# PSUM bank pooling and re-timed output-projection work beside the attention loop

A Trainium2 kernel in Tile, reviewed for correctness before it was run.

## The reference

~~~python
import math
import jax, jax.numpy as jnp
from jax import lax
import numpy as np
D_MODEL = 1024
BATCH = 1
SEQ = 1024
DEPTH = 1
CTX_LEN = 256
GRID_W = 64
MLA_HEADS = 8
NOPE_DIM = 64
ROPE_DIM = 32
V_DIM = 64
QK_DIM = NOPE_DIM + ROPE_DIM
Q_LORA = 256
KV_LORA = 128
MLA_WIDTH = MLA_HEADS * V_DIM
F_GROUPS = 4
F_GROUP_DIM = 128
F_WIDTH = F_GROUPS * F_GROUP_DIM
D_MIX = MLA_WIDTH + F_WIDTH
IN_SPLITS = (Q_LORA, KV_LORA, ROPE_DIM, MLA_WIDTH, F_WIDTH, F_WIDTH)
D_IN = sum(IN_SPLITS)
ROPE_BASE = 10000.0
Q_BLOCK = 128
LN_EPS = 1e-6
DEEPNORM_ALPHA = (2.0 * DEPTH) ** 0.25
DEEPNORM_BETA = (8.0 * DEPTH) ** -0.25
kernel_name = "hybrid_mla_fnet_prefix_block"
def _layer_norm(x, g=None, b=None):
    xf = x.astype(jnp.float32)
    mu = jnp.mean(xf, axis=-1, keepdims=True)
    var = jnp.mean(jnp.square(xf - mu), axis=-1, keepdims=True)
    y = (xf - mu) * lax.rsqrt(var + LN_EPS)
    if g is not None:
        y = y * g.astype(jnp.float32) + b.astype(jnp.float32)
    return y.astype(x.dtype)
def _rms_norm(x, g):
    xf = x.astype(jnp.float32)
    y = xf * lax.rsqrt(jnp.mean(jnp.square(xf), axis=-1, keepdims=True) + LN_EPS)
    return (y * g.astype(jnp.float32)).astype(x.dtype)
def _modulation(cvec, w_ada, b_ada):
    m = jax.nn.silu(cvec) @ w_ada + b_ada
    return jnp.split(m, 3, axis=-1)
def _axial_rope_tables(n_tokens, dtype):
    n_rows = n_tokens // GRID_W
    rows, cols = jnp.meshgrid(jnp.arange(n_rows), jnp.arange(GRID_W), indexing="ij")
    rows = rows.reshape(-1).astype(jnp.float32)
    cols = cols.reshape(-1).astype(jnp.float32)
    axis_dim = ROPE_DIM // 2
    inv_freq = ROPE_BASE ** (-jnp.arange(0, axis_dim, 2, dtype=jnp.float32) / axis_dim)
    ang = jnp.concatenate([rows[:, None] * inv_freq, cols[:, None] * inv_freq], axis=-1)
    ang = jnp.concatenate([ang, ang], axis=-1)
    return jnp.cos(ang).astype(dtype), jnp.sin(ang).astype(dtype)
def _apply_rope(x, cos, sin):
    half = x.shape[-1] // 2
    rot = jnp.concatenate([-x[..., half:], x[..., :half]], axis=-1)
    return x * cos + rot * sin
def _split_proj(h, w_in, b_in):
    proj = h @ w_in + b_in
    idx = [int(v) for v in np.cumsum(IN_SPLITS)[:-1]]
    return jnp.split(proj, idx, axis=-1)
def _mla_q(q_lat, q_norm_g, w_q_up):
    b, t, _ = q_lat.shape
    q = (_rms_norm(q_lat, q_norm_g) @ w_q_up).reshape(b, t, MLA_HEADS, QK_DIM)
    return q[..., :NOPE_DIM], q[..., NOPE_DIM:]
def _mla_kv(c_kv, kv_norm_g, w_kv_up):
    b, t, _ = c_kv.shape
    kv = (_rms_norm(c_kv, kv_norm_g) @ w_kv_up).reshape(b, t, MLA_HEADS, NOPE_DIM + V_DIM)
    return kv[..., :NOPE_DIM], kv[..., NOPE_DIM:]
def _assemble_k(k_nope, k_rope):
    b, t, h, _ = k_nope.shape
    return jnp.concatenate([k_nope, jnp.broadcast_to(k_rope[:, :, None, :], (b, t, h, ROPE_DIM))], axis=-1)
def _softmax_attend(q, k, v):
    s = jnp.einsum("bqhd,bkhd->bhqk", q, k).astype(jnp.float32) * (1.0 / math.sqrt(QK_DIM))
    p = jax.nn.softmax(s, axis=-1).astype(v.dtype)
    return jnp.einsum("bhqk,bkhv->bqhv", p, v)
def _latent_attention(q, k_lat, v_lat, k_ctx, v_ctx):
    b, s, h, d = q.shape
    k = jnp.concatenate([k_ctx, k_lat], axis=1)
    v = jnp.concatenate([v_ctx, v_lat], axis=1)
    qb = q.reshape(b, s // Q_BLOCK, Q_BLOCK, h, d).transpose(1, 0, 2, 3, 4)
    o = lax.map(lambda qi: _softmax_attend(qi, k, v), qb)
    return o.transpose(1, 0, 2, 3, 4).reshape(b, s, h * V_DIM)
def _fourier_mix(u, w_fourier, b_fourier):
    b, t, _ = u.shape
    ug = u.reshape(b, t, F_GROUPS, F_GROUP_DIM).astype(jnp.float32)
    z = jnp.fft.fft2(ug, axes=(1, 3), norm="ortho").real.astype(u.dtype).reshape(b, t, F_WIDTH)
    return z @ w_fourier + b_fourier
def _merge_out(attn, four, g_mla, g_f, w_out, b_out):
    y = jnp.concatenate([attn * jax.nn.silu(g_mla), four * jax.nn.silu(g_f)], axis=-1)
    return y @ w_out + b_out
def setup_inputs(seed: int = 0) -> dict:
    key = jax.random.key(seed)
    ks = jax.random.split(key, 20)
    f32 = jnp.float32
    nrm = lambda k, shape, s: jax.random.normal(k, shape, f32) * s
    return {
        "x": nrm(ks[0], (BATCH, SEQ, D_MODEL), 1.0),
        "c": nrm(ks[1], (BATCH, D_MODEL), 1.0),
        "ctx": nrm(ks[2], (BATCH, CTX_LEN, D_MODEL), 1.0),
        "c_ctx": nrm(ks[3], (D_MODEL,), 1.0),
        "w_ada": nrm(ks[4], (DEPTH, D_MODEL, 3 * D_MODEL), 0.5 * D_MODEL ** -0.5),
        "b_ada": nrm(ks[5], (DEPTH, 3 * D_MODEL), 0.02),
        "w_in": nrm(ks[6], (DEPTH, D_MODEL, D_IN), D_MODEL ** -0.5),
        "b_in": nrm(ks[7], (DEPTH, D_IN), 0.02),
        "q_norm_g": 1.0 + nrm(ks[8], (DEPTH, Q_LORA), 0.02),
        "w_q_up": nrm(ks[9], (DEPTH, Q_LORA, MLA_HEADS * QK_DIM), Q_LORA ** -0.5),
        "kv_norm_g": 1.0 + nrm(ks[10], (DEPTH, KV_LORA), 0.02),
        "w_kv_up": nrm(ks[11], (DEPTH, KV_LORA, MLA_HEADS * (NOPE_DIM + V_DIM)), KV_LORA ** -0.5),
        "w_fourier": nrm(ks[12], (DEPTH, F_WIDTH, F_WIDTH), F_WIDTH ** -0.5),
        "b_fourier": nrm(ks[13], (DEPTH, F_WIDTH), 0.02),
        "w_out": nrm(ks[14], (DEPTH, D_MIX, D_MODEL), DEEPNORM_BETA * D_MIX ** -0.5),
        "b_out": nrm(ks[15], (DEPTH, D_MODEL), 0.02),
        "post_ln_g": 1.0 + nrm(ks[16], (DEPTH, D_MODEL), 0.02),
        "post_ln_b": nrm(ks[17], (DEPTH, D_MODEL), 0.02),
    }
def reference(x, c, ctx, c_ctx, w_ada, b_ada, w_in, b_in, q_norm_g, w_q_up, kv_norm_g,
              w_kv_up, w_fourier, b_fourier, w_out, b_out, post_ln_g, post_ln_b):
    seq = x.shape[1]
    cos, sin = _axial_rope_tables(seq, x.dtype)
    cos_q, sin_q = cos[None, :, None, :], sin[None, :, None, :]
    cos_k, sin_k = cos[None], sin[None]
    for l in range(DEPTH):
        shift_x, scale_x, gate_x = _modulation(c, w_ada[l], b_ada[l])
        shift_c, scale_c, gate_c = _modulation(c_ctx, w_ada[l], b_ada[l])
        h_c = _layer_norm(ctx) * (1.0 + scale_c) + shift_c
        qlat_c, ckv_c, krope_c, gmla_c, fin_c, gf_c = _split_proj(h_c, w_in[l], b_in[l])
        knope_c, v_c = _mla_kv(ckv_c, kv_norm_g[l], w_kv_up[l])
        k_c = _assemble_k(knope_c, krope_c)
        h_x = _layer_norm(x) * (1.0 + scale_x[:, None, :]) + shift_x[:, None, :]
        qlat_x, ckv_x, krope_x, gmla_x, fin_x, gf_x = _split_proj(h_x, w_in[l], b_in[l])
        qnope_x, qrope_x = _mla_q(qlat_x, q_norm_g[l], w_q_up[l])
        q_x = jnp.concatenate([qnope_x, _apply_rope(qrope_x, cos_q, sin_q)], axis=-1)
        knope_x, v_x = _mla_kv(ckv_x, kv_norm_g[l], w_kv_up[l])
        k_x = _assemble_k(knope_x, _apply_rope(krope_x, cos_k, sin_k))
        attn_x = _latent_attention(q_x, k_x, v_x, k_c, v_c)
        four_x = _fourier_mix(fin_x, w_fourier[l], b_fourier[l])
        y_x = _merge_out(attn_x, four_x, gmla_x, gf_x, w_out[l], b_out[l])
        x_new = _layer_norm(DEEPNORM_ALPHA * x + gate_x[:, None, :] * y_x, post_ln_g[l], post_ln_b[l])
        if l + 1 < DEPTH:
            qnope_c, qrope_c = _mla_q(qlat_c, q_norm_g[l], w_q_up[l])
            q_c = jnp.concatenate([qnope_c, qrope_c], axis=-1)
            b, t, _ = ctx.shape
            attn_c = _softmax_attend(q_c, k_c, v_c).reshape(b, t, MLA_WIDTH)
            four_c = _fourier_mix(fin_c, w_fourier[l], b_fourier[l])
            y_c = _merge_out(attn_c, four_c, gmla_c, gf_c, w_out[l], b_out[l])
            ctx = _layer_norm(DEEPNORM_ALPHA * ctx + gate_c * y_c, post_ln_g[l], post_ln_b[l])
        x = x_new
    return x
_drawn_inputs = setup_inputs
def setup_inputs(seed=0):
    import zlib
    import numpy as np
    out = dict(_drawn_inputs(seed))
    spreads = {}
    factors = {'ctx': 8.0,
     'c_ctx': 8.0,
     'b_ada': 8.0,
     'b_in': 8.0,
     'q_norm_g': 8.0,
     'w_q_up': 8.0,
     'kv_norm_g': 8.0,
     'w_kv_up': 3.114,
     'b_fourier': 64.0,
     'b_out': 22.193,
     'post_ln_g': 7.963,
     'post_ln_b': 8.226}
    for name, (base, spread) in spreads.items():
        noise = np.random.default_rng([zlib.crc32(name.encode()), seed]).standard_normal(out[name].shape)
        drawn = base * np.exp(spread * noise) if base else spread * noise
        out[name] = __import__('jax').numpy.asarray(drawn.astype(out[name].dtype))
    for name, factor in factors.items():
        out[name] = (out[name] * factor).astype(out[name].dtype)
    return out
~~~

## The kernel before

This version passed the check below.

Parts that the change does not touch are left out, as marked.

~~~python
import math
from contextlib import ExitStack
import numpy as np
import concourse.bass as bass
import concourse.tile as tile
from concourse import mybir
from concourse.masks import make_identity
from concourse._compat import with_exitstack
F32 = mybir.dt.float32
F32R = mybir.dt.float32r
F16 = mybir.dt.float16
BF16 = mybir.dt.bfloat16
I32 = mybir.dt.int32
AF = mybir.ActivationFunctionType
ALU = mybir.AluOpType
AX = mybir.AxisListType
ET = mybir.EngineType
PSUM = bass.MemoryType.PSUM
P = 128
D = 1024
T = 1024
TC = 256
HEADS = 8
QK = 96
EPS = 1e-6
ALPHA = 2.0 ** 0.25
SCALE = 1.0 / math.sqrt(QK)
NU4 = int('30')
PVT = '1' == '1'
RP = '0' == '1'
MAN = 'PVAGS'
ON_PE = {(30, 1), (31, 0), (31, 1)}
KCUT = ((0, 1, 2, 3), (4, 5, 6, 7), (8, 9))
SEQ = "h0' s S0b f ga S0a P0 S1a P1 S1c S0c m0 l0' gv S1b c0 x1' h1' t0 Ra m1 Rv x0 c1 t1 l1' f ga gv".split()
PVL = eval('[[0,1,2,3,4],[5,6,7,8,9]]')
TABP = eval('(("to", 0),)')
HI_CUTS = (((0, 1280, 'a'),), ((0, 1280, 'a'),))
LO_CUTS = (((0, 1280, 'p'),), ((0, 1280, 'p'),))
RBE = 'p'
GME = 'p'
LAST = {30: "oe h0' S0b S0a P0 S1a P1 S1c S0c m0 l0' S1b c0 x1' T1a' T1b' t0 U1a' T1c' Ra m1 Rv x0 c1 t1 U1b' U1c'".split(),
# ... lines 42 to 44 left out
SEQ_S = "h0' S0b f ga S0a P0 S1a P1 S1c S0c m0 s l0' gv S1b c0 x1' h1' t0 Ra m1 Rv x0 c1 t1 s l1' f ga gv".split()
SEQ_O = "h0' S0b f ga S0a P0 S1a P1 S1c S0c m0 oe s l0' gv S1b c0 x1' h1' o t0 Ra m1 Rv x0 c1 t1 s l1' f ga gv oe o".split()
for _n in range(18, 22):
    LAST[_n] = SEQ_S
for _n in range(22, 30):
    LAST[_n] = SEQ_O
for _n in (22, 23):
    LAST[_n] = SEQ_O[:-1]
LAST[28] = SEQ_O + ["o"]
BESIDE = (3, 4, 5, 6, 7)
LOADS = {17: ((0, 0),), 20: ((1, 0),), 28: ((0, 1),), 29: ((1, 1),)}
STEPS = {18: (("w", 0, 0), ("m", 4), ("m", 5)), 21: (("w", 1, 0), ("m", 6), ("m", 7)), 29: (("w", 0, 1),)}
INSIDE = ((0, 31, 32), (1, 31, 33))
NHI = int('8')
EB = int('3')
FT = eval("{'k': [-1, 0, 1], 'q': [1, 2], 'r': 4, 'p': [6, 7], 'v': [13, 15, 15, 16, 17], 'g': 33}")
ETB = int('3')
LAG = int('2')
EHB = int('3')
BP = False
BQ = {"0": False, "1": True, "v": "v"}['0']
BV = False
BACC = {'dynamic_dma_scratch_size': int('1024')}
LIFT = 15.0 * math.log(2.0)
@with_exitstack
def tile_hybrid_block(ctx: ExitStack, tc: tile.TileContext, a, out, dbg=None):
    nc = tc.nc
    const = ctx.enter_context(tc.tile_pool(name="const", bufs=1))
    big = ctx.enter_context(tc.tile_pool(name="big", bufs=NU4))
    small = ctx.enter_context(tc.tile_pool(name="small", bufs=2))
    def u4(shape, dt, name):
        return big.tile(shape, dt, tag="u4", name=name)
    def u5(shape, dt, name):
        return pools["e"].tile(shape, dt, tag="E", name=name, bufs=EB)
    pools = {}
    def tr(name, tag="tr"):
        return pools["tr"].tile([P, 512], F32, tag=tag, name=name, bufs=NBANKS[tag])
    def pv_bank(name):
        return tr(name, "pv")
    def split(hi, lo, src, eng=None):
        nc.gpsimd.tensor_scalar(out=hi, in0=src, scalar1=1.0, scalar2=0.0, op0=ALU.mult, op1=ALU.add)
        (eng or nc.vector).tensor_tensor(out=lo, in0=src, in1=hi.bitcast(F32), op=ALU.subtract)
    NBANKS = {"tr": 3}
    rest = []
    def hi_v(hi, lo, src):
        nc.vector.tensor_scalar(out=hi, in0=src, scalar1=1.0, scalar2=0.0, op0=ALU.mult, op1=ALU.add)
        rest.append((hi, lo, src))
    def lo_v():
        hi, lo, src = rest.pop()
        nc.vector.tensor_tensor(out=lo, in0=src, in1=hi.bitcast(F32), op=ALU.subtract)
    def value(hi):
        return hi.bitcast(F32) if hi.dtype == F32R else hi
    def split_ps(hi, lo, ps, scale=None):
        if scale is None:
            nc.scalar.activation(out=hi, in_=ps, func=AF.Copy)
            nc.vector.tensor_tensor(out=lo, in0=ps, in1=value(hi), op=ALU.subtract)
        else:
            nc.scalar.activation(out=hi, in_=ps, func=AF.Copy, scale=scale)
            nc.vector.scalar_tensor_tensor(out=lo, in0=ps, scalar=scale, in1=value(hi),
                                           op0=ALU.mult, op1=ALU.subtract)
    def rsqrt(y, v, n):
        hv = small.tile([P, n], F32, tag="rs_v", name="rs_v")
        t = small.tile([P, n], F32, tag="rs_t", name="rs_t")
# ... lines 108 to 116 left out
    def ln_stats(mv, xt):
        st = small.tile([P, 2, 6], F32, tag="bn", name="bn")
# ... lines 119 to 124 left out
    def mm3(ps, pairs, start=True):
        n = len(pairs)
        for i, (sh, sl, mh, ml) in enumerate(pairs):
            nc.tensor.matmul(ps, lhsT=sh, rhs=mh, start=(start and i == 0), stop=False)
            nc.tensor.matmul(ps, lhsT=sh, rhs=ml, start=False, stop=False)
            nc.tensor.matmul(ps, lhsT=sl, rhs=mh, start=False, stop=(i == n - 1))
    cols = const.tile([P, 51], F32, name="cols")
    nc.sync.dma_start(out=cols, in_=a["cols"])
    cc, bada, bfm, qg, kg, bfo = (cols[:, c0:c1] for c0, c1 in ((0, 16), (16, 32), (32, 44), (44, 46), (46, 47), (47, 51)))
    lift = const.tile([P, 1], F32, name="lift")
    nc.vector.memset(lift, LIFT)
    ones1 = const.tile([P, P], F32R, name="ones1")
    nc.gpsimd.memset(ones1.bitcast(F32), 1.0)
    eps = const.tile([P, 1], F32, name="eps")
    nc.vector.memset(eps, EPS)
    ident = const.tile([P, P], F32, name="ident")
    make_identity(nc, ident)
    sel4 = const.tile([P, 4], F32, name="sel4")
# ... lines 143 to 145 left out
    pools["tr"] = tr_ctx.enter_context(tc.tile_pool(name="ps_tr", bufs=3, space=PSUM, reuse_waits="tile"))
    pools["mm"] = ps_ctx.enter_context(tc.tile_pool(name="ps_mm", bufs=5, space=PSUM, reuse_waits="tile"))
    init = start_ctx.enter_context(tc.tile_pool(name="init", bufs=int("18"), reuse_waits="tile"))
    sc32 = init.tile([P, 8, 32], F32, tag="sc32", name="sc32", bufs=1)
    nc.vector.memset(sc32, 0.0)
    nc.scalar.activation(out=sc32[:, :, 0:2], in_=cc.rearrange("p (k t) -> p k t", t=2), func=AF.Silu)
    def i4(shape, name):
        return init.tile(shape, F32, tag="i4", name=name)
    def mm(name):
        return pools["mm"].tile([P, 512], F32, tag="mm", name=name)
# ... lines 156 to 160 left out
    class WBlock:
        def __init__(self, col, late=False):
            self.late, self.col, self.hi, self.lo, self.raw = late, col, [None] * 8, [None] * 8, [None] * 2
        def load(self):
            for kh in range(2):
                self.load_half(kh)
        def load_half(self, kh):
            raw = i4([P, 4, 256], f"wr{self.col}_{kh}") if self.late else u4([P, 4, 256], F32, f"wr{self.col}_{kh}")
            nc.sync.dma_start(out=raw, in_=w_in[:, 4 * kh:4 * kh + 4, self.col:self.col + 256])
            self.raw[kh] = raw
        def split(self, kh, act=False, k0=0, k1=4):
            if k0 == 0:
                self.parts = (u4([P, 4, 256], F32R, f"wh{self.col}_{kh}"),
# ... lines 174 to 200 left out
    mod = const.tile([P, 8, 4], F32, name="mod")
    w_mod = a["w_ada"].rearrange("(k p) (s c) -> p k s c", p=P, s=3)
    GROUPS = [(i,) for i in range(8)]
# ... lines 204 to 214 left out
    def ada_mms(g):
# ... lines 216 to 222 left out
        row = small.tile([P, 256], F32, tag="h", name="row", bufs=4)
# ... lines 224 to 237 left out
    def norm_factors(tiles, which, mv=None):
        n = len(tiles)
        if mv is None:
            mv = small.tile([P, n, 2], F32, tag="mv", name=f"mv_{which}")
            for i, t in enumerate(tiles):
                ln_stats(mv[:, i, :], t)
        nm = small.tile([P, n], F32, tag="nm", name=f"nm_{which}")
        nc.vector.tensor_scalar_mul(nm, mv[:, :, 0], -1.0)
        rs = small.tile([P, n], F32, tag="rs", name=f"rs_{which}")
# ... lines 247 to 256 left out
    def modulate(tiles, dt, which, hi, lo):
# ... lines 258 to 261 left out
        h = small.tile([P, 512], F32, tag="h", name="h", bufs=4)
# ... lines 263 to 266 left out
    GATES = [(8, 1440, 0), (8, 1440 + 256, 1), (0, 416, 0), (0, 416 + 256, 1)]
# ... lines 268 to 292 left out
    def h_tile(half, dt):
        if half == 1 and dt < NHI:
            hh = hT[dt, half] = init.tile([P, 2, 512], F32R, tag="i4", name=f"h{half}{dt}")
# ... lines 296 to 298 left out
        h = small.tile([P, 512], F32, tag="h", name="h", bufs=4)
# ... lines 300 to 302 left out
    def h_first(half, dt):
        hh = hT[dt, half] = u4([P, 2, 512], F32R, f"h{half}{dt}")
        xt, sc, sh = xps[half, dt], mod[:, dt, 2:3], mod[:, dt, 0:1]
        h = small.tile([P, 512], F32, tag="h", name="h", bufs=4)
# ... lines 307 to 331 left out
    gpart = const.tile([P, 512], F32, name="gpart")
    w_gate = {}
    dram = ctx.enter_context(tc.tile_pool(name="dram", bufs=1, space=bass.MemoryType.DRAM))
    gsum = dram.tile([2, 512], F32, name="gsum")
# ... lines 336 to 348 left out
    def gate_sums():
        t = small.tile([P, 512], F32, tag="h", name="gsum", bufs=4)
# ... lines 351 to 370 left out
    with tc.manual_schedule(engines={ET.PE, ET.SP, ET.DVE, ET.Pool}):
# ... lines 372 to 407 left out
        mv1 = small.tile([P, 4, 2], F32, tag="mv", name="mv_x1")
# ... lines 409 to 488 left out
    ssq = const.tile([P, 8], F32, name="ssq")
    ssk = const.tile([P, 10], F32, name="ssk")
    rq = const.tile([P, 8], F32, name="rq")
    rk = const.tile([P, 10], F32, name="rk")
    rcos = const.tile([P, 8, 32], F32, name="rcos")
    rsin = const.tile([P, 8, 32], F32, name="rsin")
    nc.sync.dma_start(out=rcos, in_=a["rcos"])
    nc.sync.dma_start(out=rsin, in_=a["rsin"])
    def rope(dst, src, cos, sin, n, eng):
        t2 = small.tile([P, n, 32], F32, tag=f"rope{n}", name="rope", bufs=2 if n == 2 else 3)
# ... lines 499 to 507 left out
    def token_tile(t):
# ... lines 509 to 518 left out
        sq = small.tile([P, 512], F32, tag="h", name="sq", bufs=4)
# ... lines 520 to 522 left out
    def normalise(t0, t1):
# ... lines 524 to 533 left out
        for t in range(t0, t1, 2):
# ... lines 535 to 537 left out
            else:
                nc.gpsimd.tensor_scalar(out=dst, in0=src, scalar1=1.0, scalar2=0.0, op0=ALU.mult, op1=ALU.add)
    def latents_t(hf):
        cs = slice(512 * hf, 512 * hf + 512)
        for kt in range(2):
# ... lines 543 to 578 left out
    dft = const.tile([P, P], F32, name="dft")
# ... lines 580 to 599 left out
    WP = int('1')
# ... lines 601 to 616 left out
    with tc.manual_schedule(engines={ET.PE}):
# ... lines 618 to 628 left out
        pools["e"] = mid_ctx.enter_context(tc.tile_pool(name="epool", bufs=2, reuse_waits="tile"))
        qpool = mid_ctx.enter_context(tc.tile_pool(name="qpool", bufs=2, reuse_waits="tile"))
        q_sb = [qpool.tile([P, 4, 8, QK], F32, tag="q", name=f"q_sb{i}") for i in range(2)]
# ... lines 632 to 659 left out
    def ck(i, hl):
        if i < 8:
            return (ck_hi, ck_lo)[hl][:, i * P:(i + 1) * P]
        return ckc[:, hl, (i - 8) * P:(i - 7) * P]
    late = {"on": False, "a": [], "v": []}
    def on_act(f):
        late["a"].append(f) if late["on"] else f()
    def on_dve(f):
        late["v"].append(f) if late["on"] else f()
    def evac(hi, lo, ps, pool, scale=None):
        if not pool:
            sc = 1.0 if scale is None else scale
            on_act(lambda: nc.scalar.activation(out=hi, in_=ps, func=AF.Copy, scale=sc))
            if scale is None:
                on_dve(lambda: nc.vector.tensor_tensor(out=lo, in0=ps, in1=value(hi), op=ALU.subtract))
            else:
                on_dve(lambda: nc.vector.scalar_tensor_tensor(out=lo, in0=ps, scalar=sc, in1=value(hi),
                                                              op0=ALU.mult, op1=ALU.subtract))
            return
        rows, n = ps.shape[0], 1
        for d in ps.shape[1:]:
            n *= d
        t = small.tile([P, 512], F32, tag="h", name="sp", bufs=4)
        tv = t[0:rows, 0:n]
        if len(ps.shape) > 2:
            tv = tv.rearrange("p (a b) -> p a b", b=ps.shape[-1])
        nc.scalar.activation(out=tv, in_=ps, func=AF.Copy, scale=1.0 if scale is None else scale)
        nc.gpsimd.tensor_scalar(out=hi, in0=tv, scalar1=1.0, scalar2=0.0, op0=ALU.mult, op1=ALU.add)
        (nc.vector if pool == "v" else nc.gpsimd).tensor_tensor(out=lo, in0=tv, in1=value(hi), op=ALU.subtract)
    def build_kt(pair, c, pool):
        ms = slice(pair * P, (pair + 1) * P)
        n = 512 if c < 2 else 256
        pt = tr(f"kt{pair}{c}")
        src = ((ck_hi[:, 512 * c:512 * c + 512], ck_lo[:, 512 * c:512 * c + 512]) if c < 2
               else (ckc[:, 0, :], ckc[:, 1, :]))
        mm3(pt[:, 0:n], [(wk[:, 0, ms], wk[:, 1, ms], *src)])
        for e in range(2):
            s = (2 * pair + e) % NSET
            if c < 2:
                hi, lo = KTh[s][0:64, 512 * c:512 * c + 512], KTl[s][0:64, 512 * c:512 * c + 512]
            else:
                hi, lo = KTc[s][0:64, 0, :], KTc[s][0:64, 1, :]
            evac(hi, lo, pt[64 * e:64 * e + 64, 0:n], pool)
    V = {}
    def build_v(grp, i2, pool, alloc=tr):
        if grp == 0 and i2 % 2 == 0:
            V[grp, i2 // 2] = u4([P, 2, 2, 4, 2, 64], F16, f"V{grp}{i2}")
        elif i2 == 0:
            v = qpool.tile([P, 5, 2, 4, 2, 64], F16, tag="q", name="V1")
            for i in range(0, 5, 2):
                V[grp, i // 2] = v[:, i:min(i + 2, 5)]
        pt = alloc(f"v{grp}{i2}")
        for i in range(2):
            mm3(pt[:, 256 * i:256 * i + 256],
                [(ck(2 * i2 + i, 0), ck(2 * i2 + i, 1), wv[:, 0, 256 * grp:256 * grp + 256],
                  wv[:, 1, 256 * grp:256 * grp + 256])])
        vt = V[grp, i2 // 2][:, i2 % 2].rearrange("p i h l c -> p (i h) l c")
        evac(vt[:, :, 0, :], vt[:, :, 1, :], pt.rearrange("p (a c) -> p a c", c=64), pool)
    QTs = {}
    def build_qt(h, half, pool):
        pt = tr(f"qh{h}{half}")
        for i in range(4):
            nc.tensor.transpose(pt[0:QK, i * P:(i + 1) * P], q_sb[h // 4][:, h % 4, 4 * half + i, :], ident)
        QT = u4([P, 2, 512], F32R, f"QT{h}{half}")
        evac(QT[0:QK, 0, :], QT[0:QK, 1, :], pt[0:QK, :], pool, -SCALE)
        QTs[h, half] = QT
    NSET = 3
    KTh, KTl, KTc = [], [], []
    def key_rope():
        for s in range(NSET):
            KTh.append(u4([P, T], F32R, f"KTh{s}"))
            KTl.append(u4([P, T], F32R, f"KTl{s}"))
            if s == 0:
                c0 = u4([P, 2, 2, TC], F32R, "KTc0")
        KTc.extend([c0[:, 0], c0[:, 1], ckc_k1[:, 1]])
        for hf in range(3):
            n = 4 if hf < 2 else 2
            pt = tr(f"krt{hf}")
            for i in range(n):
                nc.tensor.transpose(pt[0:96, i * P:(i + 1) * P], kr[:, 4 * hf + i, :], ident)
            if hf < 2:
                cs = slice(512 * hf, 512 * hf + 512)
                split_ps(KTh[0][64:96, cs], KTl[0][64:96, cs], pt[64:96, :])
            else:
# ... lines 744 to 749 left out
    for par in range(2):
        pq = []
        for nt in range(4):
# ... lines 753 to 758 left out
            else:
                if nt % 2 == 0:
                    t2 = pools["e"].tile([P, 2, 2, 2, 4, 64], F32R, tag="ET", name=f"pqs{par}{nt}", bufs=ETB)
# ... lines 762 to 767 left out
    nyq = pools["e"].tile([72, 2, 258], F32R, tag="EH", name="nyq", bufs=EHB)
    nc.gpsimd.memset(nyq.bitcast(F32), 0.0)
    wn = pools["e"].tile([72, 2, 512], F32R, tag="EH", name="wn", bufs=EHB)
# ... lines 771 to 778 left out
    KR = int("0")
    for par, NK in enumerate((258, 256)):
# ... lines 781 to 787 left out
        if par == 0:
            AT, BT = (u5([P, 2, 2, NK], F32R, f"{ab}T0") for ab in "AB")
        else:
            both = pools["e"].tile([P, 2, 2, 2, NK], F32R, tag="ET", name="ABT1", bufs=ETB)
            AT, BT = both[:, 0], both[:, 1]
        NT_ = nyq[:, par]
# ... lines 794 to 811 left out
        if par == 0:
            wsq = small.tile([P, 512], F32R, tag="h", name="wsq", bufs=4)
            nc.scalar.activation(out=wsq, in_=wkr[:, 1, :], func=AF.Square, scale=kg)
            ones = small.tile([P, P], F32R, tag="h", name="ones", bufs=4)
# ... lines 816 to 819 left out
            vscale = const.tile([P, 2, 4], F32, name="vscale")
# ... lines 821 to 825 left out
        if par == 1:
            vrow = mm("vrow")
            dg = small.tile([P, 512], F32R, tag="h", name="dg", bufs=4)
# ... lines 829 to 833 left out
    def fourier_out(par, m, alloc):
        AT, BT, NT_ = four[par]
        NK = (258, 256)[par]
        ms = slice(m * P, (m + 1) * P)
        pa, pb = alloc(f"pa{par}{m}"), alloc(f"pb{par}{m}")
        nc.tensor.matmul(pa[:, 0:NK], lhsT=wn[:, 0, ms], rhs=NT_[:, 0:NK], start=True, stop=False)
        mm3(pa[:, 0:NK], [(wp_hi[:, gp, ms], wp_lo[:, gp, ms], AT[:, gp, 0, :], AT[:, gp, 1, :])
                          for gp in range(2)], False)
        mm3(pb[:, 0:NK], [(wm_hi[:, gp, ms], wm_lo[:, gp, ms], BT[:, gp, 0, :], BT[:, gp, 1, :])
                          for gp in range(2)])
        ta = small.tile([P, 512], F32, tag="h", name="ta", bufs=4)
        nc.scalar.activation(out=ta[:, 0:NK], in_=pa[:, 0:NK], func=AF.Identity, bias=bfo[:, m:m + 1])
        mf = mixf[m]
        if par == 0:
            outs = ((slice(0, 513, 2), 0, 257, ALU.subtract), (slice(1022, 512, -2), 1, 256, ALU.add))
        else:
            outs = ((slice(1, 512, 2), 0, 256, ALU.subtract), (slice(1023, 512, -2), 0, 256, ALU.add))
        for ks, r0, r1, op in outs:
            tf = small.tile([P, 512], F32, tag="h", name="tf", bufs=4)
# ... lines 853 to 857 left out
    for par, NK in enumerate((258, 256)):
        for m in range(4 if par == 0 else 2):
            ta = fourier_out(par, m, mm)
    ps_ctx.close()
    tr_ctx.close()
    at_ctx = ExitStack()
    pools["tr"] = at_ctx.enter_context(tc.tile_pool(name="ps_tr2", bufs=2, space=PSUM, reuse_waits="tile"))
    NBANKS.update(tr=2, pv=1)
    ps_s = at_ctx.enter_context(tc.tile_pool(name="ps_s", bufs=1, space=PSUM, reuse_waits="tile"))
    SL = [ps_s.tile([P, 1024], F32, tag=f"SL{j}", name=f"SL{j}") for j in range(2)]
    SC = ps_s.tile([P, 512], F32, tag="SC", name="SC")
    class Pair:
        def __init__(self, n):
            self.n, self.h, self.pr = n, n // 4, n % 4
            self.grp, self.e = self.h // 4, self.h % 2
            self.E, self.EH, self.ET = [None, None], [None, None], None
            self.mx = None
            self.po = None
            self.pt = {}
        def q(self, j):
            QT = QTs[self.h, self.pr // 2]
            qs = slice(((2 * self.pr + j) % 4) * P, ((2 * self.pr + j) % 4) * P + P)
            return QT[0:QK, 0, qs], QT[0:QK, 1, qs]
        def s_lat(self, j, c):
# ... lines 882 to 885 left out
            else:
                k, to = (KTc[s][0:QK, 0, :], KTc[s][0:QK, 1, :]), SC[:, 256 * j:256 * j + 256]
            mm3(to, [(*self.q(j), *k)])
        def minimum(self, j, src, dst, c):
            nc.vector.tensor_scalar(out=dst, in0=src, scalar1=0.0, scalar2=3e38, op0=ALU.add, op1=ALU.min,
                                    accum_out=self.mx[:, c:c + 1])
        def max_lat(self, j):
            if j == 0:
                self.mx = small.tile([P, 6], F32, tag="mx", name="mx")
            self.E[j] = u5([P, 1280], F32, "E")
            self.minimum(j, SL[j], self.E[j][:, 0:1024], 2 + j)
        def max_ctx(self, j):
            self.minimum(j, SC[:, 256 * j:256 * j + 256], self.E[j][:, 1024:1280], 4 + j)
        def bias(self, j):
            nc.vector.tensor_scalar(out=self.mx[:, j:j + 1], in0=self.mx[:, 2 + j:3 + j], scalar1=self.mx[:, 4 + j:5 + j],
# ... lines 901 to 905 left out
        def hi(self, j):
            self.EH[j] = pools["e"].tile([P, 2, 1280], F16, tag="EH", name="EH", bufs=EHB)
            for c0, c1, eng in HI_CUTS[j]:
                o, i = self.EH[j][:, 0, c0:c1], self.E[j][:, c0:c1]
                if eng == "a":
                    nc.scalar.activation(out=o, in_=i, func=AF.Copy)
                else:
                    {"v": nc.vector, "p": nc.gpsimd}[eng].tensor_scalar(out=o, in0=i, scalar1=1.0, scalar2=0.0,
                                                                        op0=ALU.mult, op1=ALU.add)
        def lo(self, j):
            for c0, c1, eng in LO_CUTS[j]:
                cs = slice(c0, c1)
                {"v": nc.vector, "p": nc.gpsimd}[eng].tensor_tensor(
                    out=self.EH[j][:, 1, cs], in0=self.E[j][:, cs], in1=self.EH[j][:, 0, cs], op=ALU.subtract)
            self.weights_t()
            nc.sync.dma_start(out=self.ET[:, j], in_=self.EH[j].rearrange("p l k -> p (l k)"), transpose=True)
        def weights_t(self):
            if self.ET is None:
                self.ET = pools["e"].tile([P, 2, 20, P], F16, tag="ET", name="ET", bufs=ETB)
        def on_pe(self, j):
            return (self.n, j) in ON_PE
        def e_tr(self, j, c):
            self.weights_t()
            kts = KCUT[c]
            pt = self.pt[j, c] = tr("et")
            for i, kt in enumerate(kts):
                nc.tensor.transpose(pt[:, i * P:(i + 1) * P], self.E[j][:, kt * P:(kt + 1) * P], ident)
        def e_out(self, j, c, what="av"):
# ... lines 934 to 936 left out
            if "a" in what:
                nc.scalar.activation(out=hi, in_=pt, func=AF.Copy)
            if "v" in what:
                nc.vector.tensor_tensor(out=lo, in0=pt, in1=hi, op=ALU.subtract)
        def pv(self, kts, first=False, last=False):
            if first:
                self.po = pv_bank("pv")
            po = self.po[:, 0:256]
            tiles = self.ET.rearrange("p j t q -> p (j t) q")
            for hl in range(2):
                for kt in kts:
                    v = V[self.grp, kt // 4][:, kt // 2 % 2, kt % 2, self.h % 4]
                    t, d = 10 * hl + kt, 20
                    e = tiles[:, t:t + d + 1:d, :]
                    if hl == 0:
                        nc.tensor.matmul(po, lhsT=v.rearrange("p l c -> p (l c)"), rhs=e, start=(kt == 0), stop=False)
                    else:
                        g = kt % 2
                        nc.tensor.matmul(po[64 * g:64 * g + 64], lhsT=v[:, 0], rhs=e, start=False,
                                         stop=(kt >= 8), tile_position=(0, 64 * g))
        def pv_top(self):
            mine, other = self.rows()
            self.pvt = small.tile([P, 512], F32, tag="h", name="pvt", bufs=4)
            nc.scalar.activation(out=self.pvt[mine, 0:256], in_=self.po[other, 0:256], func=AF.Copy)
            if RP:
                nc.scalar.activation(out=self.pvt[mine, 256:512], in_=self.po[mine, 0:256], func=AF.Copy)
        def rows(self):
            e = self.e
            return slice(64 * e, 64 * e + 64), slice(64 - 64 * e, 128 - 64 * e)
        def pv_out(self):
            mine, other = self.rows()
            (nc.gpsimd if RP else nc.vector).tensor_tensor(
                out=ats[self.h // 2][mine, 256 * self.pr:256 * self.pr + 256],
                in0=self.pvt[mine, 256:512] if RP else self.po[mine, 0:256], in1=self.pvt[mine, 0:256], op=ALU.add)
    ats, sums, rinv, rbs = {}, {}, {}, {}
    def sum_rows(h):
        rinv[h] = small.tile([P, 8], F32, tag="ri", name="ri", bufs=3)
        nc.vector.reciprocal(out=rinv[h], in_=sums[h])
    def finish_rows(pair, half):
        rb = small.tile([P, 4, 2, 64], F32, tag="h", name="rb", bufs=4)
        for e in range(2):
            o, i = rb[:, :, e, :], rinv[2 * pair + e][:, 4 * half:4 * half + 4].unsqueeze(2).to_broadcast([P, 4, 64])
            if RBE == "a":
                nc.scalar.activation(out=o, in_=i, func=AF.Copy)
            else:
                nc.gpsimd.tensor_scalar(out=o, in0=i, scalar1=1.0, scalar2=0.0, op0=ALU.mult, op1=ALU.add)
        rbs[pair, half] = rb
    def finish_pair(pair, half):
        hs = slice(512 * half, 512 * half + 512)
        rb = rbs[pair, half]
        pt = tr(f"r{pair}{half}")
        for i in range(4):
            nc.tensor.transpose(pt[:, i * P:(i + 1) * P], rb[:, i].rearrange("p a b -> p (a b)"), ident)
# ... lines 990 to 994 left out
    ORDER = [4, 5, 6, 7, 0, 1, 2, 3]
    wo, mix, gate = {}, {}, []
    def gate_rows():
        g = u4([P, D], F32, "gate")
        for j in range(2):
            nc.sync.dma_start(out=g[:, 512 * j:512 * j + 512], in_=gsum[j:j + 1, :].to_broadcast([P, 512]))
        gate.append(g)
    raws = {}
    def load_wo(kt, alloc=None):
        raws[kt] = alloc(f"wor{kt}") if alloc else u4([P, D], F32, f"wor{kt}")
        nc.sync.dma_start(out=raws[kt], in_=a["w_out"][kt * P:(kt + 1) * P, :])
    def prep(kt, n=1, part=None, how=None):
        part = part or (lambda name: u4([P, D], F32R, name))
        src = mixf[kt - 4] if kt >= 4 else gm[kt]
        cs = [slice(D // n * i, D // n * (i + 1)) for i in range(n)]
        def parts(to, name, c, x):
            if kt not in to:
                to[kt] = (part(f"{name}h{kt}"), part(f"{name}l{kt}"))
            (how or split_ps)(to[kt][0][:, c], to[kt][1][:, c], x[:, c])
        return ([lambda c=c: parts(wo, "wo", c, raws[kt]) for c in cs]
                + [lambda c=c: parts(mix, "m", c, src) for c in cs])
    w_fo, pending = {}, []
    w_pairs = a["w_out"].rearrange("(k p) c -> p k c", p=P)
    def load_pair(kp, c):
        raws["f", kp, c] = u4([P, 2, 512], F32, f"wof{kp}{c}")
        nc.sync.dma_start(out=raws["f", kp, c], in_=w_pairs[:, 4 + 2 * kp:6 + 2 * kp, 512 * c:512 * c + 512])
    def fo_parts(what, i, c=None):
        if what == "w":
            raw = raws["f", i, c]
            hi, lo = u4([P, 2, 512], F32R, f"wofh{i}{c}"), u4([P, 2, 512], F32R, f"wofl{i}{c}")
            for k in range(2):
                w_fo[4 + 2 * i + k, c] = (hi[:, k], lo[:, k])
            return raw, hi, lo
        mix[i] = (u4([P, T], F32R, f"mh{i}"), u4([P, T], F32R, f"ml{i}"))
        return (t.rearrange("p (k c) -> p k c", c=512) for t in (mixf[i - 4], *mix[i]))
    def rest_lo():
        while pending:
            hi, lo, raw = pending.pop(0)
            nc.vector.tensor_tensor(out=lo, in0=raw, in1=value(hi), op=ALU.subtract)
    def fo_steps(what, i, c=None):
        tiles = []
        def step(k):
            rest_lo()
            if k == 0:
                tiles.extend(fo_parts(what, i, c))
            raw, hi, lo = (t[:, k] for t in tiles)
            nc.gpsimd.tensor_scalar(out=hi, in0=raw, scalar1=1.0, scalar2=0.0, op0=ALU.mult, op1=ALU.add)
            pending.append((hi, lo, raw))
        return [lambda k=k: step(k) for k in range(2)]
    def fo_whole(what, i, c=None):
        def step():
            rest_lo()
            raw, hi, lo = fo_parts(what, i, c)
            split_ps(hi, lo, raw)
        return [step]
    gb = []
    def gate_half():
        g = u4([P, 2, 512], F32R, "gb")
        nc.sync.dma_start(out=g[:, 0].bitcast(F32), in_=gsum[0:1, :].to_broadcast([P, 512]))
        b = small.tile([P, 512], F32, tag="h", name="b", bufs=4)
        nc.sync.dma_start(out=b[0:1], in_=a["b_out"][:, 0:512])
        nc.gpsimd.memset(g[:, 1].bitcast(F32), 0.0)
        hi, lo = g[0:1, 1], g[32:33, 1]
        nc.gpsimd.tensor_scalar(out=hi, in0=b[0:1], scalar1=1.0, scalar2=0.0, op0=ALU.mult, op1=ALU.add)
        nc.gpsimd.tensor_tensor(out=lo, in0=b[0:1], in1=value(hi), op=ALU.subtract)
        gb.append((g[:, 0].bitcast(F32), g[:, 1]))
    acc, unit = {}, {"ps": None, "todo": [], "out": []}
    queue = list(BESIDE)
    def beside():
        if not unit["todo"]:
            if not queue:
                return
            t = queue.pop(0)
            unit["ps"] = tr(f"fo{t}")
            unit["todo"] = [(t, 0, 0)] + [(t, kt, j) for kt in range(4, 8) for j in range(3)]
        for _ in range(min(5, len(unit["todo"]))):
            t, kt, j = unit["todo"].pop(0)
            if kt == 0:
                nc.tensor.matmul(unit["ps"], lhsT=ones1, rhs=gb[0][1], start=True, stop=False)
                continue
            sl = slice(t * P, (t + 1) * P)
            st, w = mix[kt][j // 2][:, sl], w_fo[kt, 0][j % 2]
            nc.tensor.matmul(unit["ps"], lhsT=st, rhs=w, start=False, stop=(kt == 7 and j == 2))
        if not unit["todo"]:
            unit["out"].append((t, unit["ps"]))
    def beside_out():
        while unit["out"]:
            t, ps = unit["out"].pop(0)
            i = BESIDE.index(t)
            if i % 2 == 0:
                unit["acc"] = u4([P, 2, 512], F32, f"acc{i}")
            acc[t] = unit["acc"][:, i % 2]
            nc.vector.tensor_tensor(out=acc[t], in0=ps, in1=gb[0][0], op=ALU.mult)
    HALVES = ((0, 512), (512, 1024))
    def w_of(kt, c):
# ... lines 1090 to 1092 left out
        return [w[:, c[0] - 512 * h:c[1] - 512 * h] for w in w_fo[kt, h]]
    def out_mms(ps, t, i, cuts=HALVES):
        sl = slice(t * P, (t + 1) * P)
        kt = ORDER[i]
        mh, ml = mix[kt][0][:, sl], mix[kt][1][:, sl]
        for st, j in ((mh, 0), (mh, 1), (ml, 0)):
            for c in cuts:
                apart = c[0] < 512 and t in BESIDE
                if apart and i < 4:
                    continue
                nc.tensor.matmul(ps[c], lhsT=st, rhs=w_of(kt, c)[j], start=(i == 4 * apart and st is mh and j == 0),
                                 stop=(i == 7 and st is ml))
    def po_t(t):
        if t % 4 < 2:
            return {c: SL[t % 4][:, c[0]:c[1]] for c in HALVES}
        if t % 4 == 2:
            return {c: tr(f"o{t}{c[0]}") for c in HALVES}
        return {HALVES[0]: SC, HALVES[1]: pv_bank(f"o{t}")}
    NP = 4 * HEADS
    fills = {n: [] for n in range(NP + LAG)}
    fills[0] = [lambda: build_qt(0, 1, False)] + [lambda i2=i2: build_v(0, i2, False) for i2 in range(3, 5)]
    for h in range(HEADS - 1):
        if h % 2:
            for c in range(3):
                fills[4 * h + FT['k'][c]].append(lambda c=c, p=(h + 1) // 2: build_kt(p, c, BP))
        for hf in range(2):
            fills[4 * h + FT['q'][hf]].append(lambda hf=hf, h1=h + 1: build_qt(h1, hf, BQ))
        if h % 2:
            p = h // 2
            for hf in range(2):
                fills[4 * h + FT['r'] + hf].append(lambda hf=hf, p=p: finish_rows(p, hf))
                fills[4 * h + FT['p'][hf]].append(lambda hf=hf, p=p: finish_pair(p, hf))
    for i, n in enumerate(FT['v']):
        fills[n].append(lambda i=i: build_v(1, i, BV))
    fills[FT['g']].append(gate_rows)
    pairs = {n: Pair(n) for n in range(NP)}
    def start_head(h):
        if h % 2 == 0:
            ats[h // 2] = u4([P, T], F32, f"at{h}")
        sums[h] = small.tile([P, 8], F32, tag="sums", name="sums")
    steps, pss = [], {}
    early = [(t, i) for i in range(4) for t in range(2)]
    done = set()
# ... lines 1136 to 1138 left out
    warm = small.tile([P, 1], F32, tag="warm", name="warm")
    nc.scalar.activation(out=warm, in_=ta[:, 0:1], func=AF.Exp, scale=0.0)
    p0 = pairs[0]
    with tc.manual_schedule(engines={ET.PE}):
        VA, VB = eval('(1,3)')
        for i2 in range(VA):
            build_v(0, i2, False)
        p0.s_lat(0, 0)
        p0.s_lat(0, 1)
        p0.s_lat(0, 2)
        for i2 in range(VA, VB):
            build_v(0, i2, False, (tr, pv_bank)[i2 % 2])
        if "m0'" not in SEQ:
            p0.max_lat(0)
        if "c0'" not in SEQ:
            p0.max_ctx(0)
        if "t0'" not in SEQ:
            p0.bias(0)
# ... lines 1157 to 1164 left out
        p0.s_lat(1, 2)
        for i2 in range(VB, 3):
            build_v(0, i2, False)
        if "m1'" not in SEQ:
            p0.max_lat(1)
# ... lines 1170 to 1174 left out
            p0.exp(1)
        if "h1'" not in SEQ:
            p0.hi(1)
        if "l1'" not in SEQ:
            p0.lo(1)
        for m in range(2, 4):
            fourier_out(1, m, lambda name: tr(name, "pv" if name[:2] == "pa" else "tr"))
    for m in range(4):
        dump(f"mixf{m}", mixf[m])
    with tc.manual_schedule(engines={{'P': ET.PE, 'V': ET.DVE, 'A': ET.Activation, 'G': ET.Pool, 'S': ET.SP}[c] for c in MAN}):
        for n in range(NP + LAG):
            nxt, prv = pairs.get(n + 1), pairs.get(n - LAG)
            h = n // 4
            if nxt is not None and (n + 1) % 4 == 0:
                start_head((n + 1) // 4)
            fill = fills[n]
            for kt, r, _ in INSIDE:
                if n == r:
                    load_wo(kt)
            for kp, c in LOADS.get(n, ()):
                load_pair(kp, c)
            for st in STEPS.get(n, ()):
                steps += fo_steps(*st)
            if n == 21:
                gate_half()
            if n == 31:
                steps += fo_whole("w", 1, 1)
            for kt, _, r in INSIDE:
                if n == r:
                    steps += prep(kt)
            for op in LAST.get(n, SEQ):
                k = int(op[1]) if len(op) > 1 and op[1].isdigit() else 0
                who, c = nxt, op[0]
# ... lines 1208 to 1215 left out
                if c == "S":
                    for hf in range(3):
                        if len(op) == 2 or op[2] == "abc"[hf]:
                            who.s_lat(k, hf)
                elif c == "m":
                    who.max_lat(k)
# ... lines 1222 to 1240 left out
                elif c == "P":
                    lst = PVL[int(op[1])]
                    who.pv(lst, first=lst[0] == 0, last=lst[-1] == 9)
                elif c == "R":
                    who.pv_out() if op == "Rv" else who.pv_top()
# ... lines 1246 to 1286 left out
    tail = ctx.enter_context(tc.tile_pool(name="tail", bufs=8, reuse_waits="tile"))
    def tl(name):
        return tail.tile([P, D], F32, tag="tl", name=name)
    def tw(name):
        return tail.tile([P, D], F32R, tag="tw", name=name)
# ... lines 1292 to 1302 left out
    def finish_act(t, ps, xr):
        for c in ps:
            cs = slice(*c)
            y = small.tile([P, 512], F32, tag="h", name="y", bufs=4)
            nc.vector.tensor_tensor(out=y, in0=ps[c], in1=gate[0][:, cs], op=ALU.mult)
            nc.vector.tensor_tensor(out=xr[:, cs], in0=y, in1=xr[:, cs], op=ALU.add)
        mv = tail.tile([P, 4], F32, tag="mva", name="mva", bufs=2)
        none = tail.tile([P, D], BF16, tag="none", name="none", bufs=1)
# ... lines 1311 to 1314 left out
        rs = small.tile([P, 1], F32, tag="rsf", name="rsf")
# ... lines 1316 to 1325 left out
    def finish(t, ps):
# ... lines 1327 to 1334 left out
        st = small.tile([P, 3, 6], F32, tag="bnf", name="bnf")
        for j, c in enumerate(ps):
            cs = slice(*c)
            y = small.tile([P, 512], F32, tag="h", name="y", bufs=4)[:, 0:c[1] - c[0]]
# ... lines 1339 to 1341 left out
        mv = small.tile([P, 2], F32, tag="mvf", name="mvf")
        nc.vector.bn_aggr(out=mv, in_=st[:, 0:len(ps), :])
        rs = small.tile([P, 1], F32, tag="rsf", name="rsf")
        if t == 7:
            nm = small.tile([P, 1], F32, tag="nmf", name="nmf")
# ... lines 1347 to 1429 left out
def kernel(**inputs):
# ... lines 1431 to 1435 left out
    for name, v in arrays.items():
        feed[f"in_{name}_dram"] = v
        aps[name] = nc.dram_tensor(f"in_{name}_dram", v.shape, mybir.dt.from_np(v.dtype), kind="ExternalInput").ap()
    out = nc.dram_tensor("out_0_dram", (1024, 1024), F32, kind="ExternalOutput").ap()
# ... lines 1440 to 1444 left out
~~~

## The change

The change merges the separate PV accumulator bank and the two transpose banks into one rotating three-bank PSUM tag, so that any short-lived product can take whichever bank is free. It computes four instead of five token tiles' Fourier half of the output projection beside the attention trips, and thins the `o` operations to match. Pool is relieved by giving ScalarE the first half of each split in `fo_steps` and by moving the `b_out` row split to ScalarE and VectorE in a new `bias_rows` step. The gate and bias loads are issued one trip earlier, and both halves of `finish_rows` run in one fill.

~~~diff
--- before.py
+++ after.py
@@ -47,12 +47,11 @@
 for _n in range(18, 22):
     LAST[_n] = SEQ_S
 for _n in range(22, 30):
     LAST[_n] = SEQ_O
-for _n in (22, 23):
+for _n in (22, 23, 25, 26):
     LAST[_n] = SEQ_O[:-1]
-LAST[28] = SEQ_O + ["o"]
-BESIDE = (3, 4, 5, 6, 7)
+BESIDE = (4, 5, 6, 7)
 LOADS = {17: ((0, 0),), 20: ((1, 0),), 28: ((0, 1),), 29: ((1, 1),)}
 STEPS = {18: (("w", 0, 0), ("m", 4), ("m", 5)), 21: (("w", 1, 0), ("m", 6), ("m", 7)), 29: (("w", 0, 1),)}
 INSIDE = ((0, 31, 32), (1, 31, 33))
 NHI = int('8')
@@ -76,16 +75,13 @@
         return big.tile(shape, dt, tag="u4", name=name)
     def u5(shape, dt, name):
         return pools["e"].tile(shape, dt, tag="E", name=name, bufs=EB)
     pools = {}
-    def tr(name, tag="tr"):
-        return pools["tr"].tile([P, 512], F32, tag=tag, name=name, bufs=NBANKS[tag])
-    def pv_bank(name):
-        return tr(name, "pv")
+    def tr(name):
+        return pools["tr"].tile([P, 512], F32, tag="tr", name=name)
     def split(hi, lo, src, eng=None):
         nc.gpsimd.tensor_scalar(out=hi, in0=src, scalar1=1.0, scalar2=0.0, op0=ALU.mult, op1=ALU.add)
         (eng or nc.vector).tensor_tensor(out=lo, in0=src, in1=hi.bitcast(F32), op=ALU.subtract)
-    NBANKS = {"tr": 3}
     rest = []
     def hi_v(hi, lo, src):
         nc.vector.tensor_scalar(out=hi, in0=src, scalar1=1.0, scalar2=0.0, op0=ALU.mult, op1=ALU.add)
         rest.append((hi, lo, src))
@@ -700,16 +696,16 @@
             else:
                 hi, lo = KTc[s][0:64, 0, :], KTc[s][0:64, 1, :]
             evac(hi, lo, pt[64 * e:64 * e + 64, 0:n], pool)
     V = {}
-    def build_v(grp, i2, pool, alloc=tr):
+    def build_v(grp, i2, pool):
         if grp == 0 and i2 % 2 == 0:
             V[grp, i2 // 2] = u4([P, 2, 2, 4, 2, 64], F16, f"V{grp}{i2}")
         elif i2 == 0:
             v = qpool.tile([P, 5, 2, 4, 2, 64], F16, tag="q", name="V1")
             for i in range(0, 5, 2):
                 V[grp, i // 2] = v[:, i:min(i + 2, 5)]
-        pt = alloc(f"v{grp}{i2}")
+        pt = tr(f"v{grp}{i2}")
         for i in range(2):
             mm3(pt[:, 256 * i:256 * i + 256],
                 [(ck(2 * i2 + i, 0), ck(2 * i2 + i, 1), wv[:, 0, 256 * grp:256 * grp + 256],
                   wv[:, 1, 256 * grp:256 * grp + 256])])
@@ -860,10 +856,9 @@
             ta = fourier_out(par, m, mm)
     ps_ctx.close()
     tr_ctx.close()
     at_ctx = ExitStack()
-    pools["tr"] = at_ctx.enter_context(tc.tile_pool(name="ps_tr2", bufs=2, space=PSUM, reuse_waits="tile"))
-    NBANKS.update(tr=2, pv=1)
+    pools["tr"] = at_ctx.enter_context(tc.tile_pool(name="ps_tr2", bufs=3, space=PSUM, reuse_waits="tile"))
     ps_s = at_ctx.enter_context(tc.tile_pool(name="ps_s", bufs=1, space=PSUM, reuse_waits="tile"))
     SL = [ps_s.tile([P, 1024], F32, tag=f"SL{j}", name=f"SL{j}") for j in range(2)]
     SC = ps_s.tile([P, 512], F32, tag="SC", name="SC")
     class Pair:
@@ -939,9 +934,9 @@
             if "v" in what:
                 nc.vector.tensor_tensor(out=lo, in0=pt, in1=hi, op=ALU.subtract)
         def pv(self, kts, first=False, last=False):
             if first:
-                self.po = pv_bank("pv")
+                self.po = tr("pv")
             po = self.po[:, 0:256]
             tiles = self.ET.rearrange("p j t q -> p (j t) q")
             for hl in range(2):
                 for kt in kts:
@@ -1037,9 +1032,12 @@
             rest_lo()
             if k == 0:
                 tiles.extend(fo_parts(what, i, c))
             raw, hi, lo = (t[:, k] for t in tiles)
-            nc.gpsimd.tensor_scalar(out=hi, in0=raw, scalar1=1.0, scalar2=0.0, op0=ALU.mult, op1=ALU.add)
+            if k == 0:
+                nc.scalar.activation(out=hi, in_=raw, func=AF.Copy)
+            else:
+                nc.gpsimd.tensor_scalar(out=hi, in0=raw, scalar1=1.0, scalar2=0.0, op0=ALU.mult, op1=ALU.add)
             pending.append((hi, lo, raw))
         return [lambda k=k: step(k) for k in range(2)]
     def fo_whole(what, i, c=None):
         def step():
@@ -1050,15 +1048,17 @@
     gb = []
     def gate_half():
         g = u4([P, 2, 512], F32R, "gb")
         nc.sync.dma_start(out=g[:, 0].bitcast(F32), in_=gsum[0:1, :].to_broadcast([P, 512]))
+        nc.gpsimd.memset(g[:, 1].bitcast(F32), 0.0)
         b = small.tile([P, 512], F32, tag="h", name="b", bufs=4)
         nc.sync.dma_start(out=b[0:1], in_=a["b_out"][:, 0:512])
-        nc.gpsimd.memset(g[:, 1].bitcast(F32), 0.0)
-        hi, lo = g[0:1, 1], g[32:33, 1]
-        nc.gpsimd.tensor_scalar(out=hi, in0=b[0:1], scalar1=1.0, scalar2=0.0, op0=ALU.mult, op1=ALU.add)
-        nc.gpsimd.tensor_tensor(out=lo, in0=b[0:1], in1=value(hi), op=ALU.subtract)
+        raws["b"] = b
         gb.append((g[:, 0].bitcast(F32), g[:, 1]))
+    def bias_rows():
+        g, b = gb[0][1], raws["b"]
+        nc.scalar.activation(out=g[0:1], in_=b[0:1], func=AF.Copy)
+        nc.vector.tensor_tensor(out=g[32:33], in0=b[0:1], in1=value(g[0:1]), op=ALU.subtract)
     acc, unit = {}, {"ps": None, "todo": [], "out": []}
     queue = list(BESIDE)
     def beside():
         if not unit["todo"]:
@@ -1106,9 +1106,9 @@
         if t % 4 < 2:
             return {c: SL[t % 4][:, c[0]:c[1]] for c in HALVES}
         if t % 4 == 2:
             return {c: tr(f"o{t}{c[0]}") for c in HALVES}
-        return {HALVES[0]: SC, HALVES[1]: pv_bank(f"o{t}")}
+        return {HALVES[0]: SC, HALVES[1]: tr(f"o{t}")}
     NP = 4 * HEADS
     fills = {n: [] for n in range(NP + LAG)}
     fills[0] = [lambda: build_qt(0, 1, False)] + [lambda i2=i2: build_v(0, i2, False) for i2 in range(3, 5)]
     for h in range(HEADS - 1):
@@ -1118,10 +1118,10 @@
         for hf in range(2):
             fills[4 * h + FT['q'][hf]].append(lambda hf=hf, h1=h + 1: build_qt(h1, hf, BQ))
         if h % 2:
             p = h // 2
+            fills[4 * h + FT['r']].append(lambda p=p: (finish_rows(p, 0), finish_rows(p, 1)))
             for hf in range(2):
-                fills[4 * h + FT['r'] + hf].append(lambda hf=hf, p=p: finish_rows(p, hf))
                 fills[4 * h + FT['p'][hf]].append(lambda hf=hf, p=p: finish_pair(p, hf))
     for i, n in enumerate(FT['v']):
         fills[n].append(lambda i=i: build_v(1, i, BV))
     fills[FT['g']].append(gate_rows)
@@ -1146,9 +1146,9 @@
         p0.s_lat(0, 0)
         p0.s_lat(0, 1)
         p0.s_lat(0, 2)
         for i2 in range(VA, VB):
-            build_v(0, i2, False, (tr, pv_bank)[i2 % 2])
+            build_v(0, i2, False)
         if "m0'" not in SEQ:
             p0.max_lat(0)
         if "c0'" not in SEQ:
             p0.max_ctx(0)
@@ -1177,9 +1177,9 @@
             p0.hi(1)
         if "l1'" not in SEQ:
             p0.lo(1)
         for m in range(2, 4):
-            fourier_out(1, m, lambda name: tr(name, "pv" if name[:2] == "pa" else "tr"))
+            fourier_out(1, m, tr)
     for m in range(4):
         dump(f"mixf{m}", mixf[m])
     with tc.manual_schedule(engines={{'P': ET.PE, 'V': ET.DVE, 'A': ET.Activation, 'G': ET.Pool, 'S': ET.SP}[c] for c in MAN}):
         for n in range(NP + LAG):
@@ -1194,10 +1194,12 @@
             for kp, c in LOADS.get(n, ()):
                 load_pair(kp, c)
             for st in STEPS.get(n, ()):
                 steps += fo_steps(*st)
-            if n == 21:
+            if n == 20:
                 gate_half()
+            if n == 22:
+                steps.insert(0, bias_rows)
             if n == 31:
                 steps += fo_whole("w", 1, 1)
             for kt, _, r in INSIDE:
                 if n == r:
~~~

## The check

The check is the build for the chip, then a run in the instruction-level simulator with its race detector on. The run must end, and the outputs must be finite and agree with the reference within bounds. The ways it can end:

A. it passes
B. a data race: two accesses to the same memory (SBUF, PSUM or DRAM) that nothing orders, a PSUM bank conflict among them
C. a semaphore race: a wait that different increments can meet, or an increment or clear that is not ordered with a wait and can change what the wait sees
D. deadlock or hang: instructions wait on each other for ever, whether the build finds the cycle, the simulator stops, or the run times out
E. NaN or inf turns up in an output or on the way
F. wrong values: finite, but they differ from the reference by more than the check allows
G. a read of memory that was never written or still holds another tile's data, or an access out of bounds
H. the build refuses the kernel: no space, an operand or instruction that the hardware rules do not allow, or a check of the builder such as low-precision accumulation
I. the chip stops the program with an error

## The review, before the run

**PSUM banks.** Before, at most two `tr` tiles and one `pv` tile were live. The merged tag has three slots. In a `SEQ_O` trip the live tiles are one fill, one PV accumulator (`P0` to `Rv`) and one `fo` tile. All engines follow program order, and each last reader (`gv`, `Rv`, `oe`) precedes the allocation that needs its slot. In the tail, `po_t` takes two `tr` tiles for t=2 and one for t=3, three for these two. No cycle found.

**Count of `o`.** A unit has 1 + 4·3 = 13 matmuls, run 5, 5, 3, so three calls. Trips 22 to 29 now hold 1+1+2+1+1+2+2+2 = 12 calls for four units. The last result leaves at the `oe` that opens `LAST[30]`. This balances.

**SBUF slots.** `gb` is taken at trip 20 instead of 21, while `ck_hi` and `ck_lo` are still needed by `build_kt(3, 1)`. An estimate of live `u4` tiles there gives about 28 of 30, with some owners not shown. Later pressure falls, with two `acc` tiles instead of three. Tag `h` holds `b` over trips 20 to 22. The two `rb` tiles live in trips 8 to 11, 16 to 19, 24 to 27 and 31 to 33, and `pvt` adds one, so four slots suffice.

**Bias rows.** The memset is at trip 20 and `bias_rows` is the first `s` of trip 22, before that trip's `o`. The ScalarE write and VectorE subtract use the same tiles and are tracked. ScalarE already writes F32R halves in `split_ps`, so dtypes and numerics are sound.

**Split halves against their readers.** This is the place that deserves the least trust. `fo_steps` writes `hi` in one step and leaves `lo` in `pending`. The next step's `rest_lo()` writes it. Two `s` run per trip, one before the mid-trip `o` and one after it. That one step is popped per `s` is inferred from the six-step batches at trips 18 and 21.

- Trip 21: `w(1,0)` k0, k1.
- Trip 22: `steps.insert(0, bias_rows)` takes the first `s`; m6 k0 takes the second.
- Trip 23: first `s` is m6 k1. Its `rest_lo()` writes only the k0 `lo`; the k1 `lo` stays pending. Second `s` is m7 k0, which writes that k1 `lo`.
- Trip 24: first `s` is m7 k1, whose `lo` waits for the second `s`.

The first unit is now t=4, because `BESIDE = (4, 5, 6, 7)`. Its columns `sl` are 512:640, inside the k=1 half. Its second call, the `o` of trip 23, runs list entries 5 to 9, ending with (kt 6, j 2). That matmul takes `mix[kt][j // 2][:, sl]`, which is `ml6[:, 512:640]`. In program order these bytes are written only at the second `s` of trip 23, after the `o`.

The same happens in trip 24. Entries 10 to 12 include (7, 2), which reads `ml7[:, 512:640]` before the trailing `s`.

Dependency tracking cannot repair this, since the writer comes after the reader in the traced order. It would only make the later write wait for the matmul. The slot was claimed by the k0 write, and its upper half still holds an earlier `u4` tile's bytes, so the simulator should refuse the read.

The old version escaped twice over. Its first unit was t=3, columns 384:512 in the k=0 half. Without `bias_rows` in the queue, every m6 and m7 step also ran one `s` earlier.

The shown `beside()` does not flush `pending`. Only an unseen flush in the operation dispatcher would save it. The old version did need some flush after its last step, most naturally `rest_lo()` when `steps` is empty, which would not help at trip 23.

**Remaining doubts.** The unseen tail must handle t=3 outside `BESIDE`; `out_mms` does. The `u4` estimate leaves a small chance of a slot deadlock.

Chances: A 9%, B 2%, C 1%, D 8%, E 2%, F 5%, G 69%, H 3%, I 1%.
Forecast: G.

## The result

The version read memory that it had not written, or went out of bounds.

~~~text
RuntimeError: Attempt to read data for sbuf tensor ml6_4523 (id: 548) accessed memory that's potentially conflicting with
  - gt81_763 (line 75, id: 113)
~~~

## The repair

A later version passed the same check. Against the failing version:

~~~diff
--- before.py
+++ after.py
@@ -1192,19 +1192,19 @@
                 if n == r:
                     load_wo(kt)
             for kp, c in LOADS.get(n, ()):
                 load_pair(kp, c)
             for st in STEPS.get(n, ()):
                 steps += fo_steps(*st)
             if n == 20:
                 gate_half()
             if n == 22:
-                steps.insert(0, bias_rows)
+                bias_rows()
             if n == 31:
                 steps += fo_whole("w", 1, 1)
             for kt, _, r in INSIDE:
                 if n == r:
                     steps += prep(kt)
             for op in LAST.get(n, SEQ):
                 k = int(op[1]) if len(op) > 1 and op[1].isdigit() else 0
                 who, c = nxt, op[0]
                 if op[-1] == "'":
~~~

## Why

The cause is an order of writes and reads between two work queues, which two edits of the change upset together.

`fo_steps` splits a tile in two half steps. Each step runs `rest_lo()` first, then writes its own `hi` half, and leaves the matching `lo` half in `pending.append((hi, lo, raw))`. A `lo` half is therefore written only when a later call of `rest_lo()` flushes it, and in the code shown it is the later steps that make that call. For `mix` tiles, step k covers columns 512·k to 512·k+511.

From trip 18 to trip 29 each trip has two `s`; in trips 22 to 29 one comes before the mid-trip `o` and one after it. The dispatcher's handling of `s` and `o` is left out; one popped step per `s` and one `beside()` per `o` are inferred. The six steps added at trip 18 then fill trips 18 to 20, and the next six begin at trip 21.

In the failing version `steps.insert(0, bias_rows)` puts one more entry at the head of the queue at trip 22:

- Trip 21: `w(1,0)` k0, then k1.
- Trip 22: `bias_rows`, which flushes nothing, then m6 k0.
- Trip 23: m6 k1, which flushes only the k0 `lo`; then the `o`; then m7 k0, which flushes the k1 `lo`.

The `o` calls take `min(5, ...)` entries of a 13-entry list. Trip 22 takes entries 0 to 4. Trip 23 takes entries 5 to 9, ending in (kt 6, j 2), which reads `mix[kt][j // 2][:, sl]`, the `lo` tile `ml6`.

With `BESIDE = (4, 5, 6, 7)` the first unit is t=4, so `sl` is 512:640, in the half still pending. The slot went to `ml6` at its k0 write, so those columns still hold the earlier owner's bytes.

The tool names that owner: `ml6_4523` conflicts with `gt81_763`, allocated at line 75. By the diff's line numbers, line 75 is the `return big.tile(...)` of `u4`, so both tiles share the tag `u4`. By the same count, trip 24's (7, 2) would have met `ml7` in the same state.

By the count, both edits were needed. With t=3 first, `sl` is 384:512, in the half already written by then. That pairing with the queued `bias_rows` was not run.

The repair is one line: `bias_rows()` is called directly at trip 22. The queue moves up by one `s`: m6 k0 and k1 run in trip 22, and m7 k0, the first `s` of trip 23, flushes the k1 `lo` of m6 before the `o`. This is a cure: the write now precedes the read in code order, and `BESIDE` is unchanged. `bias_rows` still follows trip 20's memset and precedes trip 22's `o`.

In the repaired order m7 k1 is the last step of the batch queued at trip 21, in trip 23's second `s`. Its `lo` must be flushed before trip 24's `o`. The passing run implies that something does so; the line is left out. The tool message names neither the matmul nor the trip; those come from the count.

## On a chip

Yes, going by the code: the matmul comes before the VectorE write in program order, so it would use `gt81`'s old bytes as the low part of `mix` for tokens 512 to 639. That would most likely give wrong output rows with no error, since the tracked order only makes the later write wait for the matmul. No run on a chip is shown.

## The review in hindsight

The review was right in letter and tile; the tool message does not give the columns, which rest on the count. The deciding step was to write the step queue and the `o` entries side by side, trip by trip, and to note that a step leaves its `lo` for the next: "ending with (kt 6, j 2). That matmul takes `mix[kt][j // 2][:, sl]`, which is `ml6[:, 512:640]`." The tool then named `ml6`.

It also asked why the old version did not fail, and found two protections, the k=0 half of t=3 and the queue one `s` earlier. Restoring only the second was enough in the repair, which supports that reading.

It marked its two unseen supports, one step per `s` and a possible flush in the dispatcher, instead of assuming them away. No real flaw shows in the argument for G.

## What to carry to other kernels

Where a helper defers part of its write to the next call, compute for each consumer which later call completes the data, and compare that with the consumer's place in code order. One extra entry in a shared work queue delays every producer behind it, so recount the whole queue after an insert. Changing which tile a consumer starts with can also change which half it reads, so check the exact columns and not only the tile. Dependency tracking follows the traced order and cannot move a late write ahead of an early read.
